# A change to a kernel

A Trainium2 kernel in raw Bass. Each change is traced through the code before it is run; then its result is given, and at the end why.

## The inputs

From the reference program:

~~~python
D_MODEL = 1024
BATCH = 1
SEQ = 512
DEPTH = 2
GRID_W = 64
CTX_LEN = 256
A_WIDTH = 512
B_WIDTH = 512
A_CONV = 3
B_CONV = 31
AB_IN = 3 * A_WIDTH + 2 * B_WIDTH
AB_OUT = A_WIDTH + B_WIDTH
N_HEADS = 16
N_KV_HEADS = 4
HEAD_DIM = 64
Q_GROUP = N_HEADS // N_KV_HEADS
Q_W = N_HEADS * HEAD_DIM
KV_W = N_KV_HEADS * HEAD_DIM
WINDOW = 128
BLOCK = 128
ROPE_THETA = 10000.0
D_FF = 2816
FFN_CONV = 3
EPS = 1e-6
NEG_INF = -1e30
N_EVEN = (DEPTH + 1) // 2
N_ODD = DEPTH // 2
DEPTH_2 = 1
SSM_D_INNER = D_MODEL
SSM_HEAD_DIM = 64
SSM_HEADS = SSM_D_INNER // SSM_HEAD_DIM
SSM_GROUPS = 4
SSM_D_STATE = 128
SSM_CONV = 4
SSM_CHUNK = 128
SSM_CONV_DIM = SSM_D_INNER + 2 * SSM_GROUPS * SSM_D_STATE
SB_HEAD_DIM = 128
SB_HEADS = 4
SB_QBLK = 128
NSA_HEAD_DIM = 64
NSA_Q_HEADS = 8
NSA_KV_HEADS = 2
CMP_STRIDE = 16
CMP_LEN = 2 * CMP_STRIDE
SEL_BLOCK = 64
N_SEL = 8
WINDOW_2 = 512
NSA_QBLK = 32
D_FF_2 = 11 * D_MODEL // 4
NORM_EPS = 1e-6
NEG = -1e30
BIG = 1e30
D_IN = sum(IN_SPLIT_SIZES)
def setup_inputs(seed=0):
    out = dict(first_inputs(seed))
    for name, value in second_inputs(seed + 1).items():
        if name != "x":
            out[name + "_2"] = value
    return out
def setup_inputs(seed=0):
    import zlib
    import numpy as np
    out = dict(_drawn_inputs(seed))
    spreads = {}
    factors = {'norm_mix': 3.835,
     'norm_ffn': 4.564,
     'conv_b_bias': 31.07,
     'ln_b_gain': 64.0,
     'ln_b_bias': 64.0,
     'sinks': 64.0,
     'ssm_conv_b_2': 6.137,
     'ssm_norm_2': 4.276,
     'cmp_pos_k_2': 64.0,
     'cmp_pos_v_2': 35.92,
     'post_mix_norm_2': 3.132,
     'pre_ffn_norm_2': 3.379,
     'ffn_conv_b_2': 6.973,
     'post_ffn_norm_2': 47.838,
     'cmp_w1_k_2': 4.29,
     'cmp_w2_k_2': 4.15}
    for name, (base, spread) in spreads.items():
        noise = np.random.default_rng([zlib.crc32(name.encode()), seed]).standard_normal(out[name].shape)
        drawn = base * np.exp(spread * noise) if base else spread * noise
        out[name] = __import__('jax').numpy.asarray(drawn.astype(out[name].dtype))
    for name, factor in factors.items():
        out[name] = (out[name] * factor).astype(out[name].dtype)
    return out
~~~

## The kernel

This version passes the check below. Parts that the changes do not touch are left out, as marked.

~~~python
import numpy as np
import concourse.bass as bass
from concourse import mybir
from concourse.alu_op_type import AluOpType as ALU
ACT = mybir.ActivationFunctionType
F32 = mybir.dt.float32
F32R = mybir.dt.float32r
AX = mybir.AxisListType
P = 128
D = 1024
KD = D // P
TX, TC = 512, 256
TALL = TX + TC
SEG_BOTH = ((0, TX), (TX, TC))
SEG_X = ((0, TX),)
EPS = 1e-6
NEG = -1e30
FF = 2816
FFT = FF // P
PARTS = ((0, 8), (8, 8), (16, 6))
G_TILES = 9
SLOT = 8 * P
AW = 512
HD = 64
NH, NKV = 16, 4
BLK = 128
NBLK = TX // BLK
GRID_W = 64
SSM_H, SSM_G, SSM_N, SSM_P = 16, 4, 128, 64
SB_H = 4
NSA_H, NSA_G = 8, 2
CMP_STRIDE, CMP_LEN = 16, 32
NCMP = TX // CMP_STRIDE - 1
SLOPES = [2.0 ** (-8.0 * (h + 1) / NSA_H) for h in range(NSA_H)]
PARAM_COLS = [
# ... lines 36 to 42 left out
CONST_COLS = [
# ... lines 44 to 48 left out
def columns(table):
    at, out = 0, {}
    for name, width in table:
        out[name] = (at, width)
        at += width
    return out, at
PCOL, NPARAM = columns(PARAM_COLS)
CCOL, NCONST = columns(CONST_COLS)
WEIGHTS = {
# ... lines 58 to 65 left out
class Engine:
    def __init__(self, nc, eng, name):
        self.eng = eng
        self.sem = nc.alloc_semaphore(f"done_{name}")
        self.count = 0
        self.waited = {}
    def after(self, *tokens):
        for tok in tokens:
            if tok is None:
                continue
            sem, value = tok
            if self.waited.get(id(sem), 0) < value:
                self.eng.wait_ge(sem, value)
                self.waited[id(sem)] = value
    def do(self, method, *args, after=(), **kw):
        self.after(*after)
        ins = method(*args, **kw)
        ins.then_inc(self.sem, 1)
        self.count += 1
        return (self.sem, self.count)
class Turn:
    def __init__(self, aps, numbers):
        self.aps = aps
        self.only(*numbers)
    def only(self, *numbers):
        self.numbers = numbers
        self.at = 0
    def next(self):
        i = self.numbers[self.at % len(self.numbers)]
        self.at += 1
        return i, self.aps[i]
def build(nc, dram, out, plan):
# ... lines 98 to 102 left out
    V, S, T, G = nc.vector, nc.scalar, nc.tensor, nc.gpsimd
    def sbuf(name, cols, dt=F32):
        return nc.alloc_sbuf_tensor(name, [P, cols], dt)[:, :]
# ... lines 106 to 112 left out
    rstd = sbuf("rstd", TALL)
    sq_sum = sbuf("sq_sum", TALL)
    NRAW, NHALF = 3, 3
# ... lines 116 to 118 left out
    mod_row = sbuf("mod_row", 512)
    scratch_bufs = [sbuf(f"scratch{i}", TALL) for i in range(5)]
    scratch = Turn(scratch_bufs, range(5))
    side = Turn(scratch_bufs, (3, 4))
    psum = nc.alloc_psum_tensor("psum", [P, 8 * 512], F32)[:, :]
    scratch_read = [()] * 5
    bank_read = [()] * 8
    bank_at = [0]
    in_turn = [0, 8]
    def next_banks(n=1):
        first, end = in_turn
        i = (bank_at[0] + n - 1) // n * n
        if i < first or i + n > end:
            i = (first + n - 1) // n * n
        bank_at[0] = i + n
        return i, bank_cols(i, n)
    def bank_cols(i, n=1):
        return psum[:, i * 512:(i + n) * 512]
    free_at = [(nc.sbuf_base + 63) // 64 * 64]
    top = nc.sbuf_usable_end
    def place(name, cols, dt=F32, at=None):
        where = free_at[0] if at is None else at
        assert where + 4 * cols <= top, (name, where + 4 * cols - top)
        if at is None:
            free_at[0] = (where + 4 * cols + 31) // 32 * 32
        return nc.alloc_sbuf_tensor_at(name, [P, cols], dt, offset=where)[:, :]
    def tiles(ap, width):
        return ap.rearrange("p (k t) -> p k t", t=width)
# ... lines 147 to 153 left out
    arena = free_at[0]
    def param(name, i=0, n=1):
        at, _ = PCOL[name]
        return params[:, at + i:at + i + n]
    def const(name):
        at, n = CCOL[name]
        return consts[:, at:at + n]
    def f32(ap):
        return ap.bitcast(F32)
    loaded = {}
    def load(what, dst, src, after=()):
        if what not in loaded:
            loaded[what] = [nc.alloc_semaphore(f"loaded_{what}"), 0]
        sem, n = loaded[what]
        loaded[what][1] = n + 1
        act.after(*after)
        S.dma_start(dst, src).then_inc(sem, 16)
        return (sem, 16 * (n + 1))
    p_in = load("params", params, dram["params"])
    c_in = load("consts", consts, dram["consts"][:, 0:resident])
    ident = const("ident")
# ... lines 175 to 178 left out
    raw_sem = [nc.alloc_semaphore(f"loaded_raw{i}") for i in range(NRAW)]
# ... lines 180 to 182 left out
    def split_piece(i):
        name, _ = plan[i]
        _, kt, n = WEIGHTS[name]
        r, q = i % NRAW, i % NHALF
        arrived = (raw_sem[r], 16 * (i // NRAW + 1))
        reuse = (used[i - NHALF],) if i >= NHALF else ()
        a = act.do(S.copy, w_hi[q][:, 0:kt * n], raw[r][:, 0:kt * n], after=(arrived, *reuse))
        e, eng = (dve, V) if i < 16 and i % 2 else (pool, G)
        b = e.do(eng.tensor_tensor, w_lo[q][:, 0:kt * n], raw[r][:, 0:kt * n],
                 f32(w_hi[q][:, 0:kt * n]), ALU.subtract, after=(arrived, a, *reuse))
        split.append((a, b))
        raw_read.append((a, b))
# ... lines 195 to 208 left out
    def done_with_piece(tok):
        used.append(tok)
    def three_pass(dst, kt, stationary, moving, first=True, last=True):
        for k in range(kt):
            s_hi, s_lo = stationary(k)
            m_hi, m_lo = moving(k)
            for n, (a, b) in enumerate(((s_hi, m_hi), (s_hi, m_lo), (s_lo, m_hi))):
                start, stop = first and k == 0 and n == 0, last and k == kt - 1 and n == 2
                if stop:
                    return pe.do(T.matmul, dst, a, b, start=start, stop=True)
                if k == kt - 1 and n == 2:
                    return pe.do(T.matmul, dst, a, b, start=start, stop=False)
                T.matmul(dst, a, b, start=start, stop=False)
    def acts_of(hi, lo, ready, n=KD):
        return [(hi[:, k, :], lo[:, k, :], ready[k]) for k in range(n)]
# ... lines 224 to 239 left out
    def product_tokens(name, first_idx, acts, blocks, n, dsts):
# ... lines 241 to 253 left out
        return tok
    def split_acts(dst_hi, dst_lo, src, after):
        a = act.do(S.copy, dst_hi, src, after=after)
        b = dve.do(V.tensor_tensor, dst_lo, src, f32(dst_hi), ALU.subtract, after=(a, *after))
        return a, b
# ... lines 259 to 261 left out
    def add_square(k, src, width, ready):
        if k == 0:
            act.after(*sum_readers[0])
            a = act.do(S.activation, sq_sum[:, 0:width], src, ACT.Square, after=ready)
            pending_sq[:] = [(None, None, a)]
            return
        i, sq = scratch.next()
        act.after(*scratch_read[i])
        a = act.do(S.activation, sq[:, 0:width], src, ACT.Square, after=ready)
        sum_square(width)
        pending_sq.append((i, sq, a))
    def sum_square(width):
        i, sq, a = pending_sq.pop()
        if sq is None:
            sum_ready[0] = a
            return
        sum_ready[0] = dve.do(V.tensor_tensor, sq_sum[:, 0:width], sq_sum[:, 0:width], sq[:, 0:width],
                              ALU.add, after=(a, sum_ready[0]))
        scratch_read[i] = (sum_ready[0],)
# ... lines 281 to 284 left out
        bank, ps = next_banks(2)
# ... lines 286 to 292 left out
        bank_read[bank] = bank_read[bank + 1] = (a,)
# ... lines 294 to 302 left out
        def rest(k, i, t, a):
            for who, (t0, n) in enumerate(segs):
                cols = slice(t0, t0 + n)
                b = dve.do(V.scalar_tensor_tensor, h_lo[:, k, cols], t[:, cols],
                           mod[:, part * 8 + k, who:who + 1], f32(h_hi[:, k, cols]), ALU.add,
                           ALU.subtract, after=(a, *h_readers[0]))
            scratch_read[i] = (a, b)
            ready.append((a, b))
# ... lines 311 to 335 left out
    scratch_read[0] = (a, cond_ready)
    row_read = [()]
    MOD_BANK = 6
    def adaln(layer):
        pick = const("pick")
        ps = bank_cols(MOD_BANK)
        for chunk in range(12):
# ... lines 343 to 364 left out
            mod_ready[layer][chunk // 2] = m
    def steps(work, n=1):
        for _ in range(n):
            next(work, None)
    def add_gated(name, idxs, acts, layer, part, segs, squares=False, work=None):
        width = segs[-1][0] + segs[-1][1]
        for m, idx in enumerate(idxs):
# ... lines 372 to 385 left out
        return tok, d
    def conv3(src, seg_cols, taps, shifts, dst, ready, bias=None):
        lo, hi = seg_cols[0][0], seg_cols[-1][0] + seg_cols[-1][1]
        center = shifts.index(0)
# ... lines 390 to 402 left out
    def ffn(up, base, acts, segs, g_hi, g_lo, g_free, conv_w, conv_b, shifts, gate_first, func, down,
# ... lines 404 to 434 left out
        done = 0
# ... lines 436 to 444 left out
        return tok, h_used
    def ffn_layer(layer, segs, readers, work=None):
        width = segs[-1][0] + segs[-1][1]
        acts = modulated_norm("norm_ffn", layer, 3, segs)
        g_hi = tiles(place(f"g_hi{layer}", G_TILES * width, F32R, at=arena), width)
        g_lo = tiles(place(f"g_lo{layer}", G_TILES * width, F32R, at=arena + 4 * G_TILES * width), width)
        def down(part, g_acts):
            name, first = ("down", layer * 16 + part * 8) if part < 2 else ("down_end", layer * 8)
            return add_gated(name, range(first, first + KD), g_acts, layer, 5, segs,
                             squares=part == 2)[0]
# ... lines 455 to 466 left out
    PAD = 15
    UW = TALL + 4 * PAD
    CW = UW - 2 * PAD
# ... lines 470 to 479 left out
    def conv_b_taps():
        for t in range(4):
            w = lambda j: param("conv_b", j * 4 + t)
            d = dve.do(V.tensor_scalar, conv[:, t, :], upad[:, t, 0:CW], w(0), param("conv_b_bias", t),
                       ALU.mult, ALU.add, after=(u_done[t], *released))
            for j in range(1, 31):
                d = dve.do(V.scalar_tensor_tensor, conv[:, t, :], upad[:, t, j:j + CW], w(j),
                           conv[:, t, :], ALU.mult, ALU.add, after=(d,))
                if j % 5 == 0:
                    yield
            conv_done[t] = d
            yield
    taps_left = conv_b_taps()
    def some_taps(n):
        for _ in range(n):
            next(taps_left, None)
# ... lines 496 to 508 left out
        scratch_read[i] = (d,)
        bank_read[bank_v] = bank_read[bank_v + 1] = (d,)
        bank_read[bank_g] = bank_read[bank_g + 1] = (a,)
# ... lines 512 to 522 left out
        bank_read[bank_c] = bank_read[bank_c + 1] = (a,)
# ... lines 524 to 529 left out
        bank_read[bank_u] = bank_read[bank_u + 1] = (d,)
# ... lines 531 to 536 left out
        scratch_read[i] = (c,)
# ... lines 538 to 541 left out
        bank_read[bank_b] = bank_read[bank_b + 1] = (d,)
        ya = split_acts(ya_hi[:, t, :], ya_lo[:, t, :], ca, (d,))
        scratch_read[j] = ya
# ... lines 545 to 552 left out
    def mean512(src, ready):
        bank, ps = next_banks(2)
        pe.after(*bank_read[bank], *bank_read[bank + 1])
        for t in range(4):
            pe.after(*ready(t))
            for t0, n, shift in conv_cols:
                tok = pe.do(T.matmul, ps[:, t0:t0 + n], mean_ones, src(t)[:, t0 + shift:t0 + shift + n],
                            start=t == 0, stop=t == 3)
        return bank, ps, tok
    bank, ps, tok = mean512(lambda t: conv[:, t, :], lambda t: (conv_done[t],))
# ... lines 563 to 570 left out
    bank_read[bank] = bank_read[bank + 1] = (d,)
# ... lines 572 to 576 left out
    bank, ps, tok = mean512(lambda t: upad[:, t, :], lambda t: (squares[t],))
    a = act.do(S.activation, rstd, ps[:, 0:TALL], ACT.Sqrt, scale=2.0, bias=param("eps"),
               after=(tok, *rstd_readers[0]))
    bank_read[bank] = bank_read[bank + 1] = (a,)
# ... lines 581 to 592 left out
        scratch_read[i] = yb
# ... lines 594 to 610 left out
    smalls = [place(f"small{i}", 32) for i in range(3)]
    def load_const(what, dst, name, after):
        at, n = CCOL[name]
        return load(what, dst, dram["consts"][:, at:at + n], after=after)
# ... lines 615 to 619 left out
    for bank, _ in got:
        pe.after(*bank_read[bank])
    tok = product_tokens("v", 0, h, range(6), 256, [ps[:, 0:256] for _, ps in got])
    for b, (bank, ps) in enumerate(got):
        v_ready = act.do(S.copy, v_tok[:, b, :], ps[:, 0:256], after=(tok,))
        bank_read[bank] = (v_ready,)
    def rotary(dst, name, idx, segs, scale):
        bank, ps = next_banks(2)
        pe.after(*bank_read[bank], *bank_read[bank + 1])
# ... lines 629 to 634 left out
        bank_read[bank] = bank_read[bank + 1] = (a,)
        bank, ps = next_banks()
# ... lines 637 to 641 left out
        bank_read[bank] = (d1,)
        d2 = dve.do(V.tensor_tensor, q[:, 0:TX], q[:, 0:TX], cos_t, ALU.mult, after=(a, r))
        d3 = dve.do(V.tensor_tensor, dst[:, 0:TX], q[:, 0:TX], s[:, 0:TX], ALU.add, after=(d1, d2))
        scratch_read[i] = (d3,)
        scratch_read[j] = (d3,)
# ... lines 647 to 652 left out
    O_BANK = 7
    at_hi = tiles(place("at_hi", KD * TX, F32R, at=h_at), TX)
    at_lo = tiles(place("at_lo", KD * TX, F32R, at=h_at + 4 * KD * TX), TX)
    class Unit:
        pass
    def exponents(u, sink=None):
        mx, neg, tot, _, snk = (u.small[:, 4 * i:4 * i + 4] for i in range(5))
        d = dve.do(V.tensor_reduce, mx, u.s, AX.X, ALU.max, after=(*u.ready,))
# ... lines 661 to 684 left out
    def apply(u):
        if u.first:
            pe.after(*bank_read[O_BANK])
        o = psum[0:HD, O_BANK * 512:(O_BANK + 1) * 512]
        turned = []
        def turn(c0, n):
            bank, ps = next_banks()
            pe.after(*bank_read[bank])
            pe.after(u.soft)
            for h in range(4):
                t = pe.do(T.transpose, ps[0:n, h * P:(h + 1) * P], u.s[:, h, c0:c0 + n], ident)
            e = (act, dve)[len(turned) % 2]
            i, pt = scratch.next()
            e.after(*scratch_read[i])
            pt = pt[:, 0:512]
            c = e.do(S.copy if e is act else V.tensor_copy, pt[0:n, :], ps[0:n, :], after=(t,))
            bank_read[bank] = (c,)
            turned.append((i, pt, n, c, t))
        for j, (c0, n, v) in enumerate(u.keys):
            if j == 0:
                turn(c0, n)
            if j + 1 < len(u.keys):
                turn(*u.keys[j + 1][:2])
            i, pt, n, c, _ = turned[j]
            m = pe.do(T.matmul, o, v, pt[0:n, :], start=u.first and j == 0,
                      stop=u.last and j == len(u.keys) - 1, after=(c,))
            scratch_read[i] = (m,)
        u.read = turned[-1][4]
        if u.last:
            dst_hi, dst_lo = u.dst
            src = o.rearrange("p (h q) -> p h q", q=P)
            a = act.do(S.copy, dst_hi, src, after=(m, *u.dst_free))
            b = dve.do(V.tensor_tensor, dst_lo, src, f32(dst_hi), ALU.subtract, after=(a, *u.dst_free))
            bank_read[O_BANK] = (a, b)
            return a, b
        return None
    def run_units(units, scores, exps, softmax, rows, rows_free=(), work=None, per_unit=1, every=1, pause=0):
        ahead = len(rows) - 1
        done = ()
        for n in range(len(units) + ahead):
            if n < len(units):
                u = units[n]
                u.rows, u.small = rows[n % len(rows)], smalls[n % len(rows)]
                u.free = (units[n - len(rows)].read,) if n >= len(rows) else rows_free
                scores(u)
            if 0 < n <= len(units):
                softmax(units[n - 1])
            if n >= ahead:
                if work and n >= pause:
                    steps(work, per_unit if (n - pause) % every == 0 else 0)
                done = apply(units[n - ahead]) or done
            if n < len(units):
                exps(units[n])
        for _ in work or ():
            pass
        return done
    units = []
    for blk in range(NBLK):
        for g in range(NKV):
            u = Unit()
            u.blk, u.g = blk, g
            u.first = u.last = True
            near = [b for b in (blk - 1, blk, blk + 1) if 0 <= b < NBLK]
            u.near = near
            u.local = len(near) * BLK
            vs = [v_tok[:, b, g * HD:(g + 1) * HD] for b in near + [4, 5]]
            u.keys = [(i * BLK, BLK, v) for i, v in enumerate(vs)]
            half, base = g % 2, 4 * (g // 2)
            rows_ = slice(half * HD, half * HD + HD)
            u.dst = tuple(a[rows_, base:base + 4, blk * BLK:(blk + 1) * BLK] for a in (at_hi, at_lo))
            u.dst_free = (h_used,)
            units.append(u)
    def window_scores(u):
        half, base = u.g % 2, 4 * (u.g // 2)
        on = slice(half * HD, half * HD + HD)
        L = u.local + TC
        u.s = u.rows[:, 0:4 * L].rearrange("p (h l) -> p h l", l=L)
        cols = slice(u.near[0] * BLK, (u.near[-1] + 1) * BLK)
        shown = window[:, (u.near[0] - u.blk + 1) * BLK:(u.near[-1] - u.blk + 2) * BLK]
        q = lambda h: qT[on, base + h, u.blk * BLK:(u.blk + 1) * BLK]
# ... lines 765 to 781 left out
    def window_exps(u):
        exponents(u, sink=param("sinks", 4 * u.g, 4))
    def window_softmax(u):
        divide(u, sink=param("sinks", 4 * u.g, 4))
# ... lines 786 to 797 left out
    stored = nc.alloc_semaphore("stored_x")
# ... lines 799 to 806 left out
        def rest(k, i, t, a):
            b = dve.do(V.tensor_tensor, g_lo2[:, k, :], t[:, 0:TX], f32(g_hi2[:, k, :]), ALU.subtract,
                       after=(a, *readers))
            scratch_read[i] = (a, b)
            made.append((a, b))
# ... lines 812 to 825 left out
    KB8 = 8192
    def at_a(i):
        return arena2 + i * KB8
    def at_x(i):
        return x_at + i * KB8
    sb_hi = tiles(place("sb_hi", SB_H * TX, F32R, at=at_a(0)), TX)
    sb_lo = tiles(place("sb_lo", SB_H * TX, F32R, at=at_a(1)), TX)
    x_tok = tiles(place("x_tok", NBLK * D, at=at_a(2)), D)
# ... lines 834 to 843 left out
        bank, ps = next_banks()
# ... lines 845 to 849 left out
        bank_read[bank] = (a,)
    qk_ready = a
    got = [next_banks() for _ in range(4)]
    for bank, _ in got:
        pe.after(*bank_read[bank])
    tok = product_tokens("sbv", 0, h2, range(4), 512, [ps for _, ps in got])
    for c, (bank, ps) in enumerate(got):
        a = act.do(S.copy, sb_v[:, c, :], ps, after=(tok, x_stored, *released))
        bank_read[bank] = (a,)
# ... lines 859 to 862 left out
    def turn_tile(src, ready, dst, slot):
        bank, ps = next_banks()
        pe.after(*bank_read[bank])
        for c in range(4):
            t = pe.do(T.transpose, ps[:, c * P:(c + 1) * P], src[:, c * P:(c + 1) * P], ident,
                      after=(ready,))
        a = act.do(S.copy, dst, ps.rearrange("p (c f) -> p c f", f=P), after=(t, *released))
        bank_read[bank] = (a,)
        if slot is not None:
            scratch_read[slot] = (t,)
        return a
# ... lines 874 to 908 left out
        def softplus_rest(ps, s, e, i, a, n):
            d = dve.do(V.scalar_tensor_tensor, s, ps[:, 0:n], 0.0, e, ALU.max, ALU.add,
                       after=(a, *w_read))
            scratch_read[i] = (d,)
            return dve.do(V.tensor_tensor, s[:, 0:BLK], s[:, 0:BLK], const("before"), ALU.mult, after=(d,))
# ... lines 914 to 943 left out
            d = dve.do(V.tensor_tensor, wgt[:, kb, 0:BLK], wgt[:, kb, 0:BLK], const("before"), ALU.mult,
                       after=(a,))
# ... lines 946 to 948 left out
        bank, ps = next_banks()
# ... lines 950 to 956 left out
        bank_read[bank] = sb_done
# ... lines 958 to 964 left out
    ch = place("carried", D, at=cond_at)
    ssm_hi = place("ssm_hi", NBLK * D, F32R, at=at_a(2)).rearrange("p (c k t) -> p c k t", k=KD, t=BLK)
    ssm_lo = place("ssm_lo", NBLK * D, F32R, at=at_x(0)).rearrange("p (c k t) -> p c k t", k=KD, t=BLK)
# ... lines 968 to 975 left out
    gsum = ssm_small[:, 352:356]
    grec = ssm_small[:, 356:360]
    got = [next_banks() for _ in range(4)]
    for bank, _ in got:
        pe.after(*bank_read[bank])
    tok = product_tokens("dtg", 0, h2, range(4), 40, [ps[:, 0:40] for _, ps in got])
    for c, (bank, ps) in enumerate(got):
# ... lines 983 to 985 left out
        bank_read[bank] = (d, gates_ready)
    d1 = dve.do(V.tensor_scalar, tmp64, dt_t, -1.0, None, ALU.mult, after=(d,))
    d1 = dve.do(V.tensor_tensor, tmp64, tmp64, dt_t, ALU.min, after=(d1,))
    a = act.do(S.activation, tmp64, tmp64, ACT.Exp, after=(d1,))
    a = act.do(S.activation, tmp64, tmp64, ACT.Ln, bias=1.0, after=(a,))
    d = dve.do(V.scalar_tensor_tensor, dt_t, dt_t, 0.0, tmp64, ALU.max, ALU.add, after=(a,))
    a = act.do(S.activation, a_neg, param("a_log", 0, 16), ACT.Exp)
    d1 = dve.do(V.tensor_scalar, a_neg, a_neg, -1.0, None, ALU.mult, after=(a,))
    dt_ready = dve.do(V.tensor_tensor, dta, dt_t, a_neg.unsqueeze(1).broadcast_to([P, 4, 16]), ALU.mult,
                      after=(d, d1))
    z_ready = [None, None]
    def make_z():
        for half in range(2):
            got = [next_banks() for _ in range(4)]
            for bank, _ in got:
                pe.after(*bank_read[bank])
            tok = product_tokens("z", half * 4, h2, range(4), 512, [ps for _, ps in got])
            for c, (bank, ps) in enumerate(got):
                z_ready[half] = act.do(S.activation, z_tok[:, c, half * 512:(half + 1) * 512], ps,
                                       ACT.Silu, after=(tok, *sb_over))
                bank_read[bank] = (z_ready[half],)
            yield
    for e in (pe, dve):
        e.after(xbc_done["tok"], xbc_done["c"], dt_ready, *sb_over)
    nk = tiles(place("nk", 2 * TX, at=at_a(6)), TX)
    nv = tiles(place("nv", NBLK * 256, at=at_a(6) + 4096), 256)
    w1 = [place(f"cmp_w1_half{i}", 8 * P, at=at_a(7) + 4096 * i).rearrange("p (l o) -> p l o", o=P)
          for i in range(2)]
    free_at[0] = at_a(9)
    kc = place("kc", 32)
    vc = place("vc", P)
    w2 = place("cmp_w2", P)
    pos = place("cmp_pos", CMP_LEN)
    hid = place("cmp_hidden", 32)
    cd_t = place("cmp_dist", 4 * NCMP).rearrange("p (b n) -> p b n", n=NCMP)
    cv_t = place("cmp_valid", 4 * NCMP).rearrange("p (b n) -> p b n", n=NCMP)
    smalls = [place(f"nsmall{i}", 32) for i in range(2)]
    late_at = free_at[0]
    pos_blocks = tiles(place("cmp_blocks", CMP_LEN * NCMP), NCMP)
    load_const("sparse_tables", cd_t.rearrange("p b n -> p (b n)"), "cmp_dist", released)
    load_const("sparse_tables", cv_t.rearrange("p b n -> p (b n)"), "cmp_valid", released)
    sparse = {}
    def make_sparse():
        w1_read = [sb_over, sb_over]
        small_read = ()
        n_w1 = 0
        for which in range(2):
            w2_in = load("cmp_w2", w2, dram[f"cmp_w2_{which}"], after=small_read)
            pos_in = load("cmp_pos", pos, dram[f"cmp_pos_{which}"], after=small_read)
            bank, ps = next_banks()
            pe.after(*bank_read[bank])
            tok = product("nk", which, h2, SEG_X, ps)
            i, s = side.next()
            act.after(*scratch_read[i])
            a = act.do(S.copy, s[:, 0:TX], ps, after=(tok,))
            bank_read[bank] = (a,)
            for lh in range(2):
                src = s[:, lh * 16:lh * 16 + NCMP * 16].rearrange("p (n l) -> p l n", l=16)
                d = dve.do(V.tensor_tensor, pos_blocks[:, lh * 16:lh * 16 + 16, :], src,
                           pos[:, lh * 16:lh * 16 + 16].unsqueeze(2).broadcast_to([P, 16, NCMP]),
                           ALU.add, after=(a, pos_in, *small_read))
            scratch_read[i] = (d,)
            arrived = []
            for quarter in range(2):
                arrived.append(load(f"cmp_w1_{quarter}", w1[quarter].rearrange("p l o -> p (l o)"),
                                    dram[f"cmp_w1_{which}"][:, quarter * 1024:(quarter + 1) * 1024],
                                    after=w1_read[quarter]))
# ... lines 1053 to 1091 left out
        for bank, _ in got:
            pe.after(*bank_read[bank])
        tok = product_tokens("nv", 0, h2, range(4), 256, [ps[:, 0:256] for _, ps in got])
        for c, (bank, ps) in enumerate(got):
            a = act.do(S.copy, nv[:, c, :], ps[:, 0:256], after=(tok, *sb_over))
            bank_read[bank] = (a,)
        sparse["ready"] = (a, *small_read)
        yield
    def both():
        yield from make_z()
        yield from make_sparse()
    scan_work = both()
    def heads(ap, width=SSM_P):
        return ap.rearrange("p (h w) -> p h w", w=width)
    def per_head(ap, width=SSM_P):
        n = ap.shape[1]
        return ap.unsqueeze(2).broadcast_to([P, n, width])
    in_turn[:] = [0, 6]
    ch_read, xdt_read, small_read = (), (), ()
    st_ready = None
    for c in range(NBLK):
        tokens = slice(c * BLK, (c + 1) * BLK)
        bank, ps = next_banks()
        pe.after(*bank_read[bank])
        t = pe.do(T.matmul, ps[:, 0:16], const("upto"), dta[:, c, :], start=True, stop=True)
        ea_ready = act.do(S.activation, e_acum, ps[:, 0:16], ACT.Exp, after=(t, *ch_read))
        bank_read[bank] = (ea_ready,)
        dx = dve.do(V.tensor_tensor, heads(x_dt), heads(x_tok[:, c, :]), per_head(dt_t[:, c, :]), ALU.mult,
                    after=(*xdt_read,))
        if c < NBLK - 1:
            bank, ps = next_banks()
# ... lines 1123 to 1128 left out
            t = pe.do(T.matmul, ps[:, 0:16], mean_ones, dta[:, c, :], start=True, stop=True)
            last_ready = act.do(S.activation, e_last, ps[:, 0:16], ACT.Exp, scale=float(D),
                                after=(t, *small_read))
            bank_read[bank] = (last_ready,)
        pe.after(*bank_read[6], *bank_read[7])
        ps_y = bank_cols(6, 2)
        pre = {}
        def prepare(g):
            i, w = scratch.next()
            dve.after(*scratch_read[i])
            cb = w[:, 512:512 + P]
            w = w[:, 0:512]
            d = dve.do(V.tensor_tensor, heads(w, P),
                       const("upto").unsqueeze(1).broadcast_to([P, 4, P]),
                       per_head(dta[:, c, 4 * g:4 * g + 4], P), ALU.mult)
            bank, ps = next_banks()
            pe.after(*bank_read[bank])
            t = pe.do(T.matmul, ps, const("later"), w, start=True, stop=True, after=(d,))
            a = act.do(S.activation, w, ps, ACT.Exp, after=(t,))
            bank_read[bank] = (a,)
            bank, ps = next_banks()
            pe.after(*bank_read[bank])
            t = pe.do(T.matmul, ps[:, 0:P], bT[:, g, tokens], cT[:, g, tokens], start=True, stop=True)
            d = dve.do(V.tensor_tensor, cb, ps[:, 0:P], const("upto"), ALU.mult, after=(t,))
            bank_read[bank] = (d,)
            d = dve.do(V.tensor_tensor, heads(w, P), heads(w, P),
                       cb.unsqueeze(1).broadcast_to([P, 4, P]), ALU.mult, after=(a, d))
            pre[g] = (i, w, d)
        prepare(0)
        for g in range(SSM_G):
            if g + 1 < SSM_G:
                prepare(g + 1)
            if c == 0 and g % 2 == 0 or g == 1:
                steps(scan_work)
            i, w, ready = pre[g]
            pe.after(ready, dx)
            for h in range(4):
                col = (4 * g + h) * SSM_P
                t_y = pe.do(T.matmul, ps_y[:, col:col + SSM_P], w[:, h * P:(h + 1) * P],
                            x_dt[:, col:col + SSM_P], start=True, stop=True)
            scratch_read[i] = (t_y,)
        y = z_tok[:, c, :]
        ch_ready = []
        if c > 0:
            for half in range(2):
                bank, ps = next_banks()
                pe.after(*bank_read[bank])
                for g2 in range(2):
                    g = 2 * half + g2
                    t = pe.do(T.matmul, ps[:, g2 * 256:(g2 + 1) * 256], cT[:, g, tokens], state[:, g, :],
                              start=True, stop=True, after=(st_ready,))
                cols = slice(half * 512, (half + 1) * 512)
                d = dve.do(V.tensor_tensor, heads(ch[:, cols]), heads(ps),
                           per_head(e_acum[:, 8 * half:8 * half + 8]), ALU.mult, after=(t, ea_ready))
                bank_read[bank] = (d,)
                ch_ready.append(d)
            st_read = t
        if c:
            steps(scan_work)
        i0, s0 = scratch.next()
        dve.after(*scratch_read[i0])
        i1, s1 = scratch.next()
        dve.after(*scratch_read[i1])
        for half, s in enumerate((s0, s1)):
            cols = slice(half * 512, (half + 1) * 512)
            s = s[:, 0:512]
            d = dve.do(V.tensor_tensor, heads(s), heads(x_tok[:, c, cols]),
                       per_head(param("ssm_d", 8 * half, 8)), ALU.mult)
            d = dve.do(V.tensor_tensor, s, s, ps_y[:, cols], ALU.add, after=(d, t_y))
            if c > 0:
                d = dve.do(V.tensor_tensor, s, s, ch[:, cols], ALU.add, after=(d, ch_ready[half]))
            d = dve.do(V.tensor_tensor, y[:, cols], y[:, cols], s, ALU.mult, after=(d, z_ready[half]))
        y_ready = d
        bank_read[6] = bank_read[7] = (d,)
        scratch_read[i0] = (d,)
        scratch_read[i1] = (d,)
        ch_read = (d,)
        xdt_read = (t_y,)
        i, sq = scratch.next()
        act.after(*scratch_read[i])
        a = None
        for g in range(SSM_G):
            a = act.do(S.activation, sq[:, 0:256], y[:, g * 256:(g + 1) * 256], ACT.Square,
                       accum_out=gsum[:, g:g + 1], after=(a, y_ready))
        scratch_read[i] = (a,)
        a = act.do(S.activation, gsum, gsum, ACT.Sqrt, scale=1.0 / 256, bias=param("eps"), after=(a,))
        if c < NBLK - 1:
            xe = dve.do(V.tensor_tensor, heads(x_dt), heads(x_dt), per_head(to_end), ALU.mult,
                        after=(end_ready, dx, t_y))
            for half in range(2):
                bank, ps = next_banks()
                pe.after(*bank_read[bank])
                for g2 in range(2):
                    g = 2 * half + g2
                    t = pe.do(T.matmul, ps[:, g2 * 256:(g2 + 1) * 256], b_tok[:, c, g * P:(g + 1) * P],
                              x_dt[:, g * 256:(g + 1) * 256], start=True, stop=True, after=(xe,))
                st = state[:, 2 * half:2 * half + 2, :].rearrange("p g c -> p (g c)")
                if c == 0:
                    d = dve.do(V.tensor_copy, st, ps, after=(t,))
                else:
                    d = dve.do(V.tensor_tensor, heads(st), heads(st), per_head(e_last[:, 8 * half:8 * half + 8]),
                               ALU.mult, after=(last_ready, st_read))
                    d = dve.do(V.tensor_tensor, st, st, ps, ALU.add, after=(d, t))
                bank_read[bank] = (d,)
            st_ready = d
            small_read = (d,)
            xdt_read = (t,)
        steps(scan_work)
        r = dve.do(V.reciprocal, grec, gsum, after=(a,))
        for g in range(SSM_G):
            d = dve.do(V.tensor_scalar, y[:, g * 256:(g + 1) * 256], y[:, g * 256:(g + 1) * 256],
                       grec[:, g:g + 1], None, ALU.mult, after=(r, y_ready))
        turned = []
        for half in range(2):
            bank, ps = next_banks()
            pe.after(*bank_read[bank])
            for j in range(4):
                t = pe.do(T.transpose, ps[:, j * P:(j + 1) * P],
                          y[:, (4 * half + j) * P:(4 * half + j + 1) * P], ident, after=(d,))
            turned.append((bank, ps))
        for half, (bank, ps) in enumerate(turned):
            gain_b = param("ssm_norm", 4 * half, 4).unsqueeze(2).broadcast_to([P, 4, P])
            i, s = scratch.next()
            dve.after(*scratch_read[i])
            s3 = heads(s[:, 0:512], P)
            m = dve.do(V.tensor_tensor, s3, heads(ps, P), gain_b, ALU.mult, after=(t,))
            bank_read[bank] = (m,)
            ssm_done = split_acts(ssm_hi[:, c, 4 * half:4 * half + 4, :],
                                  ssm_lo[:, c, 4 * half:4 * half + 4, :], s3, (m, t))
            scratch_read[i] = ssm_done
    in_turn[:] = [0, 8]
    for _ in scan_work:
        pass
    scan_over = (*ssm_done, t, d, t_y)
    nq = tiles(place("nq", 4 * TX, at=at_a(4)), TX)
    nsa_hi = tiles(place("nsa_hi", 4 * TX, F32R, at=at_a(5)), TX)
    nsa_lo = tiles(place("nsa_lo", 4 * TX, F32R, at=at_a(7)), TX)
    nsa_rows = [place("nsa_scores0", 2048, at=at_x(2)), place("nsa_scores1", 2048, at=at_a(8))]
    dist = place("dist", 512, at=late_at)
    TOTALS = 3
    totals = [place(f"total{i}", TX, at=w) for i, w in enumerate((cond_at, cond_at + 2048, late_at + 2048))]
    c_in = load_const("sparse_tables", dist, "dist", sparse["ready"])
    for m in range(4):
        bank, ps = next_banks()
        pe.after(*bank_read[bank])
        tok = product("nq", m, h2, SEG_X, ps)
        a = act.do(S.activation, nq[:, m, :], ps, ACT.Copy, scale=HD ** -0.5, after=(tok, *scan_over))
        bank_read[bank] = (a,)
    for e in (pe, dve, act):
        e.after(a, c_in, gates_ready, *scan_over, *sparse["ready"])
    in_turn[:] = [0, 7]
    units = []
    for blk in range(NBLK):
        for g in range(NSA_G):
            for branch in range(3):
# ... lines 1284 to 1291 left out
                u.dst = tuple(a_[g * HD:(g + 1) * HD, :, blk * BLK:(blk + 1) * BLK]
                              for a_ in (nsa_hi, nsa_lo))
                u.dst_free = scan_over
                units.append(u)
    def sparse_scores(u):
        on = slice(u.g * HD, (u.g + 1) * HD)
        q = lambda h: nq[on, h, u.blk * BLK:(u.blk + 1) * BLK]
        buf = u.rows
# ... lines 1300 to 1312 left out
        L = (u.blk + 1) * BLK
        u.s = buf[:, 0:4 * L].rearrange("p (h l) -> p h l", l=L)
        for h in range(4):
# ... lines 1316 to 1318 left out
            d = dve.do(V.scalar_tensor_tensor, u.s[:, h, :], dist[:, TX - L:TX], SLOPES[4 * u.g + h],
                       ps[:, 0:L], ALU.mult, ALU.add, after=(t, *u.free))
            bank_read[bank] = (d,)
        u.ready = (d,)
    def sparse_softmax(u):
        g0 = u.branch * NSA_H + 4 * u.g
        valid = None
        if u.branch == 0:
            valid = cv_t[:, u.blk, :].unsqueeze(1).broadcast_to([P, 4, NCMP])
        divide(u, gates=gates[:, u.blk, g0:g0 + 4], valid=valid)
    ssm_acts = [(ssm_hi[:, :, k, :], ssm_lo[:, :, k, :], ssm_done) for k in range(KD)]
    sb_acts = acts_of(sb_hi, sb_lo, [sb_done] * 4, 4)
    def merge_branch(n, m, name, acts, total, first, buffers):
        bank_g, ps_g = next_banks()
        pe.after(*bank_read[bank_g])
        tok = product("gate", 8 * n + m, h2, SEG_X, ps_g)
        j, sg = buffers.next()
        act.after(*scratch_read[j])
        a = act.do(S.activation, sg[:, 0:TX], ps_g, ACT.Sigmoid, after=(tok,))
        bank_read[bank_g] = (a,)
        yield
        bank, ps = next_banks()
        pe.after(*bank_read[bank])
        tok = product(name, m, acts, SEG_X, ps)
        dst = total if first is None else sg
        d = dve.do(V.tensor_tensor, dst[:, 0:TX], sg[:, 0:TX], ps, ALU.mult, after=(a, tok))
        bank_read[bank] = (d,)
        if first is not None:
            d = dve.do(V.tensor_tensor, total[:, 0:TX], total[:, 0:TX], sg[:, 0:TX], ALU.add,
                       after=(d, first))
        scratch_read[j] = (d,)
        merged[m] = d
        h_used[0] = tok
        yield
    merged, h_used = {}, [None]
    def merge_early():
        for m in range(TOTALS):
            yield from merge_branch(0, m, "br_ssm", ssm_acts, totals[m], None, side)
    nsa_done = run_units(units, sparse_scores, exponents, sparse_softmax, nsa_rows, work=merge_early(), every=3, pause=8)
    attn_over = (*nsa_done, units[-1].read, units[-2].read)
    in_turn[:] = [0, 8]
    scratch.only(0, 1, 2)
    nsa_acts = acts_of(nsa_hi, nsa_lo, [nsa_done] * 4, 4)
    mix_at = [base + 2048 * i for base in (at_x(2), at_a(8), at_a(4), at_a(6)) for i in range(4)]
    mix = []
    for m in range(KD):
        hi = place(f"mix_hi{m}", TX, F32R, at=mix_at[2 * m])
        lo = place(f"mix_lo{m}", TX, F32R, at=mix_at[2 * m + 1])
        if m < TOTALS:
            total = totals[m]
        else:
            i, total = scratch.next()
            dve.after(*scratch_read[i])
            for _ in merge_branch(0, m, "br_ssm", ssm_acts, total, None, side):
                pass
        for _ in merge_branch(1, m, "br_sb", sb_acts, total, merged[m], side):
            pass
        for _ in merge_branch(2, m, "br_nsa", nsa_acts, total, merged[m], side):
            pass
        mix_done = split_acts(hi, lo, total[:, 0:TX], (merged[m], *attn_over))
        if m >= TOTALS:
            scratch_read[i] = mix_done
        mix.append((hi, lo, mix_done))
    h_used = tok = h_used[0]
    scratch.only(*range(5))
    y2 = tiles(place("y2", KD * TX, at=at_a(0)), TX)
    x2 = tiles(place("x2", KD * TX, at=at_a(2)), TX)
    x_in = load("x_again", x2, dram["x_spill"].rearrange("k p t -> p k t"), after=(x_stored, tok))
    y_done = []
    for m in range(KD):
        bank, ps = next_banks()
# ... lines 1390 to 1392 left out
        bank_read[bank] = (a,)
        y_done.append(a)
        add_square(m, y2[:, m, :], TX, (a,))
    def add_normed(name, squares):
# ... lines 1397 to 1441 left out
def by_feature(w):
    k, m = w.shape
    return w.reshape(k // P, P, m // P, P).transpose(2, 1, 0, 3).reshape(m // P, P, -1)
def by_rows(w, kt, n):
    k, m = w.shape
    return w.reshape(k // P // kt, kt, P, m // n, n).transpose(3, 0, 2, 1, 4).reshape(-1, P, kt * n)
def column(v):
    return np.ascontiguousarray(v.reshape(-1, P).T)
def head_order(per_tile):
    return np.concatenate([np.arange(h * HD, (h + 1) * HD) for h in per_tile])
Q_ORDER = head_order([8 * (i // 4) + i % 4 + 4 * s for i in range(8) for s in range(2)])
NQ_ORDER = head_order([i + 4 * s for i in range(4) for s in range(2)])
def constants():
# ... lines 1455 to 1465 left out
    half = HD // 2
# ... lines 1467 to 1476 left out
    c["cos"] = np.tile(np.cos(ang), (4, 1))
    c["sin"] = np.tile(np.sin(ang), (4, 1))
# ... lines 1479 to 1490 left out
def kernel(**inputs):
# ... lines 1492 to 1499 left out
    def rows(v, part):
        return v[PARTS[part][0] * P:sum(PARTS[part]) * P]
# ... lines 1502 to 1526 left out
    def same(v):
        return np.broadcast_to(v.reshape(1, -1), (P, v.size))
# ... lines 1529 to 1557 left out
        count, kt, cols = WEIGHTS[n]
# ... lines 1559 to 1562 left out
    for _ in range(2):
        nc = bacc.Bacc("TRN2", target_bir_lowering=False, num_devices=1)
        dram = {n: nc.dram_tensor(f"in_{n}", list(v.shape), F32, kind="ExternalInput").ap()
                for n, v in arrays.items()}
        dram["x_spill"] = nc.dram_tensor("x_spill", [KD, P, TX], F32, kind="Internal").ap()
        out = nc.dram_tensor("out_features", [KD, P, TX], F32, kind="ExternalOutput").ap()
# ... lines 1569 to 1573 left out
~~~

## The check

Each version is built for the chip and then run in the instruction-level simulator with its race detector on. The run must end, and the outputs must be finite and agree with the reference within bounds. A version can fail by a data race, a semaphore race, a deadlock, NaN or inf, wrong values, a read of memory that it has not written, or a refusal by the build. The simulator fills memory that was never written with NaN and refuses most reads of bytes that still belong to an earlier tile.

## Change 1, to the kernel above

~~~diff
--- before.py
+++ after.py
@@ -1107,6 +1107,31 @@
         n = ap.shape[1]
         return ap.unsqueeze(2).broadcast_to([P, n, width])
     in_turn[:] = [0, 6]
+    def finish(c, y, y_ready, a):
+        r = dve.do(V.reciprocal, grec, gsum, after=(a,))
+        for g in range(SSM_G):
+            d = dve.do(V.tensor_scalar, y[:, g * 256:(g + 1) * 256], y[:, g * 256:(g + 1) * 256],
+                       grec[:, g:g + 1], None, ALU.mult, after=(r, y_ready))
+        turned = []
+        for half in range(2):
+            bank, ps = next_banks()
+            pe.after(*bank_read[bank])
+            for j in range(4):
+                t = pe.do(T.transpose, ps[:, j * P:(j + 1) * P],
+                          y[:, (4 * half + j) * P:(4 * half + j + 1) * P], ident, after=(d,))
+            turned.append((bank, ps))
+        for half, (bank, ps) in enumerate(turned):
+            gain_b = param("ssm_norm", 4 * half, 4).unsqueeze(2).broadcast_to([P, 4, P])
+            i, s = scratch.next()
+            dve.after(*scratch_read[i])
+            s3 = heads(s[:, 0:512], P)
+            m = dve.do(V.tensor_tensor, s3, heads(ps, P), gain_b, ALU.mult, after=(t,))
+            bank_read[bank] = (m,)
+            done = split_acts(ssm_hi[:, c, 4 * half:4 * half + 4, :],
+                              ssm_lo[:, c, 4 * half:4 * half + 4, :], s3, (m, t))
+            scratch_read[i] = done
+        return (*done, t)
+    unfinished = None
     ch_read, xdt_read, small_read = (), (), ()
     st_ready = None
     for c in range(NBLK):
@@ -1158,6 +1183,8 @@
         for g in range(SSM_G):
             if g + 1 < SSM_G:
                 prepare(g + 1)
+            if g == 1 and c > 0:
+                finish(*unfinished)
             if c == 0 and g % 2 == 0 or g == 1:
                 steps(scan_work)
             i, w, ready = pre[g]
@@ -1185,33 +1212,6 @@
             st_read = t
         if c:
             steps(scan_work)
-        i0, s0 = scratch.next()
-        dve.after(*scratch_read[i0])
-        i1, s1 = scratch.next()
-        dve.after(*scratch_read[i1])
-        for half, s in enumerate((s0, s1)):
-            cols = slice(half * 512, (half + 1) * 512)
-            s = s[:, 0:512]
-            d = dve.do(V.tensor_tensor, heads(s), heads(x_tok[:, c, cols]),
-                       per_head(param("ssm_d", 8 * half, 8)), ALU.mult)
-            d = dve.do(V.tensor_tensor, s, s, ps_y[:, cols], ALU.add, after=(d, t_y))
-            if c > 0:
-                d = dve.do(V.tensor_tensor, s, s, ch[:, cols], ALU.add, after=(d, ch_ready[half]))
-            d = dve.do(V.tensor_tensor, y[:, cols], y[:, cols], s, ALU.mult, after=(d, z_ready[half]))
-        y_ready = d
-        bank_read[6] = bank_read[7] = (d,)
-        scratch_read[i0] = (d,)
-        scratch_read[i1] = (d,)
-        ch_read = (d,)
-        xdt_read = (t_y,)
-        i, sq = scratch.next()
-        act.after(*scratch_read[i])
-        a = None
-        for g in range(SSM_G):
-            a = act.do(S.activation, sq[:, 0:256], y[:, g * 256:(g + 1) * 256], ACT.Square,
-                       accum_out=gsum[:, g:g + 1], after=(a, y_ready))
-        scratch_read[i] = (a,)
-        a = act.do(S.activation, gsum, gsum, ACT.Sqrt, scale=1.0 / 256, bias=param("eps"), after=(a,))
         if c < NBLK - 1:
             xe = dve.do(V.tensor_tensor, heads(x_dt), heads(x_dt), per_head(to_end), ALU.mult,
                         after=(end_ready, dx, t_y))
@@ -1233,33 +1233,39 @@
             st_ready = d
             small_read = (d,)
             xdt_read = (t,)
+        i0, s0 = scratch.next()
+        dve.after(*scratch_read[i0])
+        i1, s1 = scratch.next()
+        dve.after(*scratch_read[i1])
+        for half, s in enumerate((s0, s1)):
+            cols = slice(half * 512, (half + 1) * 512)
+            s = s[:, 0:512]
+            d = dve.do(V.tensor_tensor, heads(s), heads(x_tok[:, c, cols]),
+                       per_head(param("ssm_d", 8 * half, 8)), ALU.mult)
+            d = dve.do(V.tensor_tensor, s, s, ps_y[:, cols], ALU.add, after=(d, t_y))
+            if c > 0:
+                d = dve.do(V.tensor_tensor, s, s, ch[:, cols], ALU.add, after=(d, ch_ready[half]))
+            d = dve.do(V.tensor_tensor, y[:, cols], y[:, cols], s, ALU.mult, after=(d, z_ready[half]))
+        y_ready = d
+        bank_read[6] = bank_read[7] = (d,)
+        scratch_read[i0] = (d,)
+        scratch_read[i1] = (d,)
+        ch_read = (d,)
+        i, sq = scratch.next()
+        act.after(*scratch_read[i])
+        a = None
+        for g in range(SSM_G):
+            a = act.do(S.activation, sq[:, 0:256], y[:, g * 256:(g + 1) * 256], ACT.Square,
+                       accum_out=gsum[:, g:g + 1], after=(a, y_ready))
+        scratch_read[i] = (a,)
+        a = act.do(S.activation, gsum, gsum, ACT.Sqrt, scale=1.0 / 256, bias=param("eps"), after=(a,))
         steps(scan_work)
-        r = dve.do(V.reciprocal, grec, gsum, after=(a,))
-        for g in range(SSM_G):
-            d = dve.do(V.tensor_scalar, y[:, g * 256:(g + 1) * 256], y[:, g * 256:(g + 1) * 256],
-                       grec[:, g:g + 1], None, ALU.mult, after=(r, y_ready))
-        turned = []
-        for half in range(2):
-            bank, ps = next_banks()
-            pe.after(*bank_read[bank])
-            for j in range(4):
-                t = pe.do(T.transpose, ps[:, j * P:(j + 1) * P],
-                          y[:, (4 * half + j) * P:(4 * half + j + 1) * P], ident, after=(d,))
-            turned.append((bank, ps))
-        for half, (bank, ps) in enumerate(turned):
-            gain_b = param("ssm_norm", 4 * half, 4).unsqueeze(2).broadcast_to([P, 4, P])
-            i, s = scratch.next()
-            dve.after(*scratch_read[i])
-            s3 = heads(s[:, 0:512], P)
-            m = dve.do(V.tensor_tensor, s3, heads(ps, P), gain_b, ALU.mult, after=(t,))
-            bank_read[bank] = (m,)
-            ssm_done = split_acts(ssm_hi[:, c, 4 * half:4 * half + 4, :],
-                                  ssm_lo[:, c, 4 * half:4 * half + 4, :], s3, (m, t))
-            scratch_read[i] = ssm_done
+        unfinished = (c, y, y_ready, a)
+    ssm_done = finish(*unfinished)
     in_turn[:] = [0, 8]
     for _ in scan_work:
         pass
-    scan_over = (*ssm_done, t, d, t_y)
+    scan_over = (*ssm_done, d, t_y)
     nq = tiles(place("nq", 4 * TX, at=at_a(4)), TX)
     nsa_hi = tiles(place("nsa_hi", 4 * TX, F32R, at=at_a(5)), TX)
     nsa_lo = tiles(place("nsa_lo", 4 * TX, F32R, at=at_a(7)), TX)
~~~

### Trace

1. Hunks in the diff's order.
 - Hunk 1 defines `finish(c, y, y_ready, a)`: the reciprocal into `grec`, scaling of `y`, eight transposes into two banks, gain multiply and `split_acts` into `ssm_hi`/`ssm_lo`. It returns `(*done, t)`.
 - Hunk 2 calls `finish(*unfinished)` at `g == 1` for `c > 0`.
 - Hunk 3 removes the y/square block from before the state update; `xdt_read = (t_y,)` goes with it.
 - Hunk 4 puts that block after the state update, stores `unfinished`, calls `finish` once after the loop and shortens `scan_over`.

2. Facts on ordering. `do` emits waits, then one instruction that adds 1 to its engine's semaphore. Every token that `do` returns names an instruction already emitted. The Trainium skill's PSUM page states that the ScalarE and VectorE queues are strict FIFO and that matmuls complete in program order, so a count covers earlier work there. Each engine's semaphore has one incrementing engine and is never cleared in the printed lines.

3. Runs of `finish`. c=0 stores (0, y0, ...). c=1 finishes chunk 0 after `prepare(2)`, c=2 finishes chunk 1, c=3 finishes chunk 2, and the call after the loop finishes chunk 3. Each chunk is finished once. `y` is `z_tok[:, c, :]`, a separate slice per chunk, so the next chunk does not overwrite it.

4. Can chunk c+1 overwrite `gsum` before chunk c's reciprocal reads it? The new Square waits on `y_ready` of c+1. That VectorE token comes after `finish(c)`'s `r`, emitted at g=1 of the same trip. `grec` is rewritten by an `r` that waits on `a`, which follows that `y_ready`, later than the previous scaling. Both uses are ordered, and read-after-write goes through `after=(a,)` and `after=(r, y_ready)`.

5. `x_dt`: with `xdt_read = (t_y,)` gone, what guards the next `dx`? For c=0,1,2 the state block sets `xdt_read = (t,)`, a PE token later than `t_y`. For c=3 no later `dx` exists. `xe` rewrites `x_dt` after `(end_ready, dx, t_y)`, and the moved y block does not read `x_dt`. It closes.

6. State moved ahead of y. For c>0 the `ch` matmuls read old state earlier in the trip, and `st` is rewritten after `(last_ready, st_read)` with `st_read = t` of those matmuls. `ch` itself is consumed later by y on `ch_ready[half]`. `e_acum` is rewritten after `ch_read`, set to the last y token. `small_read` still follows the state update. The six lines around `to_end` are left out, but its reader `xe` still precedes that token.

7. Banks 6 and 7: `ps_y` stays live through the state update, which draws banks from 0 to 5 because `in_turn` is [0, 6]. The next trip's `pe.after(*bank_read[6], *bank_read[7])` waits on y's final token. `finish` takes two consecutive banks of the six; each waits on its recorded reader, and `m` is recorded as the new reader. The transposes wait on `d`, the last scaling. No bank is handed out twice between its write and its recorded reader.

8. Overlay: `ssm_hi` and `x_tok` both start at `at_a(2)` with 1024 columns per chunk. Does a late write hit live `x_tok`? `finish(c)` writes only chunk c's 4096 bytes per partition, after `m`, a VectorE token later than that chunk's `dx` and y reads. Delay helps here.

9. Main scratch turn, start s. Chunk 0 now takes 7 slots: four prepares, s0, s1, sq. At c=1, from p=s+7: pre0=p, pre1=p+1, pre2=p+2, `finish` p+3 and p+4, pre3=p+5, the same slot as p. pre0's `scratch_read` is already `t_y` of g=0 by then. s0, s1 and sq reuse slots of pre1, pre2 and a `finish` buffer, all recorded. Later trips take 9 with the same shape. Within this turn nothing live is overwritten.

10. The `side` turn draws from slots 3 and 4 of the same buffers, and `make_sparse` writes one while pre slots may be live and unrecorded. Could the shifted rotation collide? Step calls are four in c=0 (g=0, 1, 2, end), then three per chunk (g=1, after `ch`, end). The first nk copy falls on call 3: c=0, g=2, live pre slots s+2 and s+3 as before the diff. For the calls at g=1, the live pair modulo 5 changes: c=1 from {s, s+1} to {s+3, s+4}; c=2 from {s+4, s} to {s+2, s+3}; c=3 from {s+3, s+4} to {s+1, s+2}.

11. The second nk copy would hurt only if its step were call 5, 8 or 11 and its slot were in that pair. The yields in the left-out part of `make_sparse` decide the call, and earlier left-out code decides s. Calls after `ch` and at chunk end have no live pre slot. This stays open and cannot be charged as a fault from printed lines; it is the main doubt.

12. The end: `ssm_done` is now three tokens. `scan_over` unpacks it, and it contains the final transpose `t`, so the removed separate `t` is covered; `d` is y's last token and the final split is later on VectorE. `ssm_acts` passes the longer tuple to `product`, whose body is left out. `after(*tokens)` takes any number. The final `finish` runs before `in_turn[:] = [0, 8]` and before `nq` reuses arena space under `scan_over`.

13. Deadlock and legality: moved instructions keep their operands and only wait on earlier emitted tokens, so the change adds no cycle. VectorE reads one PSUM input in `m` and in the y add, the gain and sums being in SBUF. No allocation grows.

14. Weighing: `gsum`, `x_dt`, state, banks 6 and 7 and the overlay are all closed by printed waits. The riskiest new access is chunk c+1's Square into `gsum`, closed by `after=(a, y_ready)` with `y_ready` queued behind `r`. The side-slot collision is possible but not shown, and would be a data race. The forecast is a pass, with that reserve.

Verdict before the run: it passes the check (chance of passing: 71 in 100).

### Result

The version failed with a data race.

~~~text
RaceCondition: Single-core race (core 0)
WRITE(scratch0) without proper synchronization with prior op READ(scratch0) which is PE instruction #8913, but this WRITE is only synchronized with PE instructions through #8911.
Prior Instruction I-16159 :  PE Matmult out=[dt.float32@psum_set+3328:[[4096, 128], [1, 64]]] in=[dt.float32@x_dt_15438_set+256:[[1024, 128], [1, 64]], dt.float32@scratch0_set:[[768, 128], [1, 128]]] start_tensor_calc=True stop_tensor_calc=True tile_size=(128, 128) tile_position=(0, 0)  update:S[done_pe]++1
Current Instruction I-16149 : DVE TensorTensor out=[dt.float32@scratch0_set:[[768, 128], [1, 512]]] in=[dt.float32@psum_set+512:[[4096, 128], [1, 512]], dt.float32@params_set+656:[[925, 128], [1, 4], [0, 128]]] op=AluOpType.mult  update:S[done_dve]++1
Prior Instruction Traceback:
  File 
~~~

## Trying a fix

The message's writer is VectorE I-16149, the gain multiply `m` in `finish`; the reader is PE #8913, whose output at psum column 3328 = 6*512 + 256 makes it `t_y` of g=1, h=0. The write is ordered only through PE #8911. The reader's larger number, I-16159, shows that it is emitted later, so no token for it existed. Change 1's call at `g == 1` draws two slots after `prepare(2)`, with pre1 and pre2 live and unrecorded. Five slots would give p+3 and p+4. Three, likely left by an unseen `scratch.only(0, 1, 2)`, give p and p+1, and p+1 is pre1; step 9 counted five. A repair must draw both slots with no pre slot live. Calling before `prepare(2)` would only move the collision; after the group loop every `t_y` is recorded.

~~~diff
--- before.py
+++ after.py
@@ -1184,6 +1184,4 @@
             if g + 1 < SSM_G:
                 prepare(g + 1)
-            if g == 1 and c > 0:
-                finish(*unfinished)
             if c == 0 and g % 2 == 0 or g == 1:
                 steps(scan_work)
@@ -1195,4 +1193,6 @@
                             x_dt[:, col:col + SSM_P], start=True, stop=True)
             scratch_read[i] = (t_y,)
+        if c > 0:
+            finish(*unfinished)
         y = z_tok[:, c, :]
         ch_ready = []
~~~

After the group loop all four `scratch_read[i] = (t_y,)` are set, so `finish` waits for the matmuls whatever the length of the turn. It still runs one chunk late, ahead of the next `gsum` Square, and the prepares again draw consecutive slots. Its two banks come from 0 to 5 with recorded readers. The remaining risk is a second fault that the race hid, in the moved state update or in the `side` slots; with three main slots the latter are disjoint. Chance of passing: 88 in 100.

The patched version passed the check.

The pass confirms that drawing the two gain slots after the last group's `t_y` closes the race: a cure in simulation, not run on a chip. The late finish and the early state update stay; the interleaving of `finish` with the group matmuls is given up. A slot count of three remains a guess at left-out lines, which the pass does not test, since the new place is safe for other lengths too. No other printed place needs the mend. The sentence above that a repair must draw both slots with no pre slot live is too strict: with three slots, a call at `g == 3` before that group's matmuls, where no `prepare` follows and only pre3 is live, would draw p+4 and p+5, and neither is pre3's slot, p+3.

## Why change 1 failed

The rule that decides comes from the code: `dve.after(*scratch_read[i])` protects only readers already recorded, so a slot is free for a new draw once its group's `scratch_read[i] = (t_y,)` has been emitted. Before the change the gain block stood after the group loop, where that held for all four.

A chip would be harmed: VectorE and TensorE are independent, the Trainium skill's overview says, and whenever `m` runs first the matmuls take gained `y` as weights (not run).

The trace in hindsight. Step 9 went wrong: "Within this turn nothing live is overwritten." It numbers the draws rightly, but with "pre3=p+5, the same slot as p" it took the five slots of `Turn(scratch_bufs, range(5))` as still in force during the scan, without asking whether `only` had narrowed them.

The message rules five out, since p+3 and p+4 would then both miss pre1's slot. Printed code argues against five too. `merge_branch` keeps `sg`, a slot of `side`, live across a `yield`, recording it only at `scratch_read[j] = (d,)`, while `apply` draws from `scratch` in between. Over three units a five-slot turn would probably come round to it, so the main turn had presumably already excluded 3 and 4; nothing printed between the scan and `run_units` does that.

Step 10 rests on the same five slots: if the turn has three, its live pairs modulo 5 are wrong, and its side collision is in any case not the reported fault. With disjoint slots it cannot occur against the pre slots, in the failing version or the patched version. Step 11 weighs its calls by those pairs, and step 14 repeats that doubt as the only reserve. Step 14 also names the Square into `gsum` as the riskiest new access, when the riskiest was `m` writing a main slot while `pre[1]` and `pre[2]` had no recorded reader.

To carry over. When a block that draws from a rotating buffer set is moved between filling a slot and recording its reader, count the live slots and the draws made while they are live against the numbers in force there, not those at creation. Where `only` can narrow the set, look for the call in force, and if it is not shown, infer its state from how the other users must stay apart.
